# A change to a kernel

A Trainium2 kernel in Tile. Each change is traced through the code before it is run; then its result is given, and at the end why.

## The inputs

From the reference program:

~~~python
D_MODEL = 1024
BATCH = 1
SEQ = 512
DEPTH = 2
CHUNK = 64
Q_BLOCK = 128
PLE_DIM = 256
RMS_EPS = 1e-6
SSM_GROUP_CH = 16
SSM_GROUPS = 16
SSM_WIDTH = SSM_GROUPS * SSM_GROUP_CH
SSM_STATE = 64
FOX_HEADS = 4
FOX_HEAD_DIM = 64
MLA_HEADS = 4
MLA_NOPE_DIM = 64
MLA_ROPE_DIM = 32
MLA_V_DIM = 64
MLA_Q_LORA = 192
MLA_KV_LORA = 128
ROPE_BASE = 10000.0
CHK_HEADS = 4
CHK_HEAD_DIM = 64
LEFT_CHUNKS = 8
REL_CLIP = 256
N_BRANCHES = 4
BRANCH_WIDTH = 256
IN_SIZES = (SSM_WIDTH,
            FOX_HEADS * FOX_HEAD_DIM, FOX_HEADS * FOX_HEAD_DIM, FOX_HEADS * FOX_HEAD_DIM, FOX_HEADS,
            MLA_Q_LORA, MLA_KV_LORA, MLA_ROPE_DIM,
            CHK_HEADS * CHK_HEAD_DIM, CHK_HEADS * CHK_HEAD_DIM, CHK_HEADS * CHK_HEAD_DIM)
D_IN = sum(IN_SIZES)
D_FF = 2816
N_EXPERTS = 8
TOP_K = 2
D_FF_EXPERT = 1408
MOE_BLOCK = 256
N_DENSE = (DEPTH + 1) // 2
N_MOE = DEPTH // 2
kernel_name = "hybrid_streaming_encoder_block"
~~~

The reference program's inputs, by name, type and shape:

~~~text
x: float32 [1, 512, 1024]
p: float32 [2, 1, 512, 256]
positions: int32 [1, 512]
w_in: float32 [2, 1024, 2148]
ssm_a_re: float32 [2, 16, 64]
ssm_a_im: float32 [2, 16, 64]
ssm_log_dt: float32 [2, 16]
ssm_b_re: float32 [2, 16, 64, 16]
ssm_b_im: float32 [2, 16, 64, 16]
ssm_c_re: float32 [2, 16, 16, 64]
ssm_c_im: float32 [2, 16, 16, 64]
ssm_d: float32 [2, 16, 16]
ssm_w_glu: float32 [2, 256, 256]
fox_b_f: float32 [2, 4]
mla_g_q: float32 [2, 192]
mla_w_uq: float32 [2, 192, 384]
mla_g_kv: float32 [2, 128]
mla_w_ukv: float32 [2, 128, 512]
chk_rel_bias: float32 [2, 4, 513]
w_branch: float32 [2, 4, 256, 1024]
w_gate: float32 [2, 4, 1024, 1024]
b_gate: float32 [2, 4, 1024]
w_o: float32 [2, 1024, 1024]
g_mix: float32 [2, 1024]
g_ffn: float32 [2, 1024]
ffn_w1: float32 [1, 1024, 2816]
ffn_w3: float32 [1, 1024, 2816]
ffn_w2: float32 [1, 2816, 1024]
moe_w_router: float32 [1, 1024, 8]
moe_b_router: float32 [1, 8]
moe_w1: float32 [1, 8, 1024, 1408]
moe_w3: float32 [1, 8, 1024, 1408]
moe_w2: float32 [1, 8, 1408, 1024]
g_ple: float32 [2, 1024]
ple_w_gate: float32 [2, 1024, 1024]
ple_w_up: float32 [2, 256, 1024]
g_final: float32 [1024]
~~~

## The kernel

This version passes the check below. Parts that the changes do not touch are left out, as marked.

~~~python
import math
from contextlib import ExitStack
import numpy as np
import concourse.bass as bass
import concourse.tile as tile
from concourse import mybir
from concourse._compat import with_exitstack
F = mybir.dt.float32
FR = mybir.dt.float32r
BF = mybir.dt.bfloat16
I32 = mybir.dt.int32
AF = mybir.ActivationFunctionType
OP = mybir.AluOpType
AX = mybir.AxisListType
PSUM = bass.MemoryType.PSUM
DRAM = bass.MemoryType.DRAM
D = 1024
S = 512
NT = 4
NK = 8
LAYERS = 2
FF = 2816
FE = 1408
NE = 8
EPS = 1e-6
NEG = -1.0e30
TWO_PI = 2.0 * math.pi
C1 = 6.28125
C2 = float(np.float32(np.floor((TWO_PI - C1) * 2.0 ** 19) / 2.0 ** 19))
# ... lines 30 to 37 stand in the diff
    act = nc.scalar.activation
    tt = nc.vector.tensor_tensor
    ts = nc.vector.tensor_scalar
    stt = nc.vector.scalar_tensor_tensor
    gts = nc.gpsimd.tensor_scalar
    gtt = nc.gpsimd.tensor_tensor
    mm = nc.tensor.matmul
    def new_pool(name, bufs=1, space=None, side="left"):
        if space is None:
            return tc.tile_pool(name=name, bufs=bufs, side=side, reuse_waits="tile")
        return tc.tile_pool(name=name, bufs=bufs, space=space)
    def pool(name, bufs, space=None):
        return ctx.enter_context(new_pool(name, bufs, space))
    const = pool("const", 1)
    stat = pool("stat", 1)
    wp = pool("wp", 4)
    tmp = pool("tmp", 2)
    small = pool("small", 2)
    pa = pool("pa", 4, PSUM)
    pb = pool("pb", 4, PSUM)
    dr = pool("dr", 1, DRAM)
    def bank_a():
        return pa.tile([128, 512], F, name="a", tag="a")
    def bank_b():
        return pb.tile([128, 512], F, name="b", tag="b")
    X = []
    for t in range(NT):
# ... lines 65 to 71 stand in the diff
    sgn = cst[:, 385:386]
    qa_a, qa_b = cst[:, 386:387], cst[:, 387:388]
    ka_a, ka_b = cst[:, 388:389], cst[:, 389:390]
    iota8 = cst[:, 392:400]
    rev8 = cst[:, 400:408]
# ... lines 77 to 82 stand in the diff
        raw = p.tile([128, slot], F, name="wraw", tag=tag + "raw", bufs=raw_bufs)
        hi = p.tile([128, slot], FR, name="whi", tag=tag + "hi", bufs=bufs)
        lo = p.tile([128, slot], FR, name="wlo", tag=tag + "lo", bufs=bufs)
        r = raw[:, :n]
        if len(src.shape) == 3:
            r = r.rearrange("p (a b) -> p a b", a=src.shape[1])
        nc.sync.dma_start(out=r, in_=src)
        act(hi[:, :n], raw[:, :n], AF.Copy)
        tt(out=lo[:, :n], in0=raw[:, :n], in1=hi[:, :n].bitcast(F), op=OP.subtract)
        h, l = hi[:, :n], lo[:, :n]
        if len(shape) == 3:
            h = h.rearrange("p (a b) -> p a b", a=shape[1])
            l = l.rearrange("p (a b) -> p a b", a=shape[1])
        if len(shape) == 4:
            h = h.rearrange("p (a b c) -> p a b c", a=shape[1], b=shape[2])
            l = l.rearrange("p (a b c) -> p a b c", a=shape[1], b=shape[2])
        return h, l
    def at(w, *i):
        return w[0][i], w[1][i]
    ALL = slice(None)
    def mm3(o, a, b, start, stop):
        mm(o, a[0], b[0], start=start, stop=False)
        mm(o, a[0], b[1], start=False, stop=False)
        mm(o, a[1], b[0], start=False, stop=stop)
    def split(ps, hi, lo, scale=None):
        if scale is None:
            act(hi, ps, AF.Copy)
            tt(out=lo, in0=ps, in1=hi.bitcast(F), op=OP.subtract)
        else:
            act(hi, ps, AF.Copy, scale=scale)
            stt(lo, ps, scale, hi.bitcast(F), op0=OP.mult, op1=OP.subtract)
# ... lines 114 to 118 left out
    def norm_rows(t, gb, xn):
        ss = small.tile([128, 1], F, name="ss", tag="ss", bufs=4)
        act(xn, X[t], AF.Square, accum_out=ss)
        r = rstd_of(ss, 1, D)
        stt(xn, X[t], r[:, 0:1], gb, op0=OP.mult, op1=OP.mult)
    def gain_rows(src, np_):
        gb = np_.tile([128, D], F, name="gb", tag="gb", bufs=1)
        nc.sync.dma_start(out=gb, in_=src.to_broadcast([128, D]))
        return gb
    def to_T(xn, t, hT):
        for h in range(2):
            ps = bank_b()
            for k in range(4):
                nc.tensor.transpose(ps[:, k * 128:(k + 1) * 128],
                                    xn[:, (4 * h + k) * 128:(4 * h + k + 1) * 128], ident)
            p3 = ps.rearrange("p (k q) -> p k q", k=4)
# ... lines 135 to 153 left out
        ts(n, n, MAGIC, None, op0=OP.subtract)
# ... lines 155 to 167 left out
    def setup():
# ... lines 169 to 188 left out
        with new_pool("sp", side="right") as sp:
# ... lines 190 to 193 left out
            def T(nm):
                return sp.tile(sh3, F, name=nm)
            dt, mag, th, sn, cs, t1, t2, den, nr = (T("s" + str(i)) for i in range(9))
# ... lines 197 to 231 left out
    def s5_prep(l, h):
        hs = slice(4 * h, 4 * h + 4)
        with new_pool("s5p", side="right") as p:
# ... lines 235 to 292 left out
            e1 = p.tile([128, 4, 64], F, name="e1", tag="bz")
# ... lines 294 to 398 left out
        ps = bank_a()
# ... lines 400 to 413 left out
    def rows_t(chunks, nper, width, hT, nk, consume, **kw):
        ws = [load(chunks(c), [128, min(nper, nk - c * nper), width], **kw) for c in range((nk + nper - 1) // nper)]
# ... lines 416 to 422 left out
    def residual(h):
        def f(t, ps):
            xs = X[t][:, h * 512:(h + 1) * 512]
            tt(out=xs, in0=xs, in1=ps, op=OP.add)
        return f
    def attention(ap, kind, qT, kT, V, vh, yps, a, T):
        for b in range(4):
# ... lines 430 to 438 left out
            src = s
            if kind == "chk":
                sb = ap.tile([128, S], F, name="sb", tag="sb", bufs=2)
                tt(out=sb[:, :n], in0=s[:, :n], in1=T[:, S - n:S], op=OP.add)
                src = sb
# ... lines 444 to 459 left out
    def mixer(l, first):
        with ExitStack() as mx_stack:
# ... lines 462 to 467 left out
            A = [ab.tile([128, S], F, name=f"A{m}") for m in range(NK)]
# ... lines 469 to 473 left out
            def gates(bi, dst):
                g = []
                for m in range(NK):
# ... lines 477 to 480 left out
                    t_ = dst(m)
# ... lines 482 to 484 left out
            def product(bi, yT, g, first):
                for m in range(NK):
                    if m % 4 == 0:
                        wb = load(I["w_branch"][l, bi, m // 4], [128, 2, 512])
# ... lines 489 to 574 left out
            def unit_chk(pr, V, yT):
# ... lines 576 to 584 left out
                for a in range(2):
                    h = 2 * pr + a
                    T = ap.tile([128, S], F, name="T", tag="T", bufs=2)
# ... lines 588 to 609 left out
            def unit_mla(pr, V, yT):
                qs = [qk_tile(f"mq{a}") for a in range(2)]
                ks = [qk_tile(f"mk{a}") for a in range(2)]
                sc = 96.0 ** -0.5
                for i in range(2):
                    ps = bank_a()
                    ws = slice((2 * i + pr) * 128, (2 * i + pr) * 128 + 128)
# ... lines 617 to 646 left out
            def ring(m):
# ... lines 648 to 677 left out
    def ffn(l):
        with new_pool("hp") as hp, ExitStack() as fs:
            hT = norm_T(I["g_ffn"][l:l + 1, :], hp)
            fp = fs.enter_context(new_pool("ffn"))
            for half in range(2):
                G = []
                for f in range(11):
                    fi = half * 11 + f
                    pss = []
                    for w_ in ("ffn_w1", "ffn_w3"):
# ... lines 688 to 693 left out
                        pss.append(ps)
                    t_ = fp.tile([128, S], F, name="t", tag="t", bufs=2)
                    act(t_, pss[0], AF.Silu)
                    tt(out=t_, in0=t_, in1=pss[1], op=OP.mult)
                    g = (fp.tile([128, S], FR, name="g_hi", bufs=12), fp.tile([128, S], FR, name="g_lo", bufs=12))
                    split(t_, g[0], g[1])
                    G.append(g)
                def dn(ps, f, t, w):
                    q = slice(t * 128, (t + 1) * 128)
                    mm3(ps, at(G[f], ALL, q), at(w, ALL, f % 2, ALL), start=(f == 0), stop=(f == 10))
                def src(h, f):
                    return I["ffn_w2"][half, h, :, f:f + min(2, 11 - f), :]
                for h in range(2):
                    if half == 0 or h == 0:
                        pss = [bank_b() for _ in range(NT)]
                        for f in range(11):
                            if f % 2 == 0:
                                w = load(src(h, f), [128, min(2, 11 - f), 512])
# ... lines 712 to 715 left out
                    else:
                        ws = [load(src(h, f), [128, min(2, 11 - f), 512], pool=fp, bufs=6) for f in range(0, 11, 2)]
                        for t in range(NT):
                            ps = bank_b()
                            for f in range(11):
                                dn(ps, f, t, ws[f // 2])
                            residual(h)(t, ps)
    def ple(l):
        with new_pool("hp") as hp, ExitStack() as fs:
            hT = norm_T(I["g_ple"][l:l + 1, :], hp)
            pp = fs.enter_context(new_pool("ple"))
            U = pp.tile([128, NT, D], F, name="U")
            pT = load(I["pT"][l], [128, 2, S])
            for h in range(2):
                w = load(I["ple_w_up"][l, h], [128, 2, 512])
                for t in range(NT):
                    q = slice(t * 128, (t + 1) * 128)
                    ps = bank_a()
                    for k in range(2):
                        mm3(ps, at(pT, ALL, k, q), at(w, ALL, k, ALL), start=(k == 0), stop=(k == 1))
                    act(U[:, t, h * 512:(h + 1) * 512], ps, AF.Copy, scale=0.5)
            def con(h):
                def f(t, ps):
                    t_ = pp.tile([128, S], F, name="t", tag="t", bufs=3)
                    act(t_, ps, AF.Tanh, scale=0.5)
                    stt(t_, t_, 1.0, U[:, t, h * 512:(h + 1) * 512], op0=OP.add, op1=OP.mult)
                    xs = X[t][:, h * 512:(h + 1) * 512]
                    tt(out=xs, in0=xs, in1=t_, op=OP.add)
# ... lines 744 to 760 stand in the diff
            return rt.tile([128, NT, NE], F, name=nm)
        def T2(nm):
            return rt.tile([128, NT], F, name=nm)
        def bt(a):
# ... lines 765 to 776 stand in the diff
            hT = norm_T(I["g_ffn"][l:l + 1, :], hp, rows_out=hd)
            w = load(I["moe_w_router"], [128, NK, NE])
            ps = bank_a()
            for k in range(NK):
                mm3(ps[0:8], at(w, ALL, k, ALL), at(hT, ALL, k, ALL), start=(k == 0), stop=(k == NK - 1))
        lgT = rt.tile([8, S], F, name="lgT")
        nc.vector.tensor_copy(lgT, ps[0:8])
        ps = bank_a()
        for t in range(NT):
# ... lines 786 to 792 stand in the diff
            fi = T2(f"fi{i}")
            nc.vector.tensor_reduce(out=m_, in_=L, axis=AX.X, op=OP.max)
            tt(out=o_, in0=L, in1=bt(m_), op=OP.is_equal)
            tt(out=o_, in0=o_, in1=be(rev8), op=OP.mult)
            nc.vector.tensor_reduce(out=fi, in_=o_, axis=AX.X, op=OP.max)
            tt(out=o_, in0=be(rev8), in1=bt(fi), op=OP.is_equal)
            if i == 0:
                stt(L, o_, -3.0e38, L, op0=OP.mult, op1=OP.add)
            oh.append(o_)
            mv.append(m_)
        sel = rt.tile([128, NT, NE], BF, name="sel")
        tt(out=sel, in0=oh[0], in1=oh[1], op=OP.add)
        ps = bank_b()
        for t in range(NT):
            o = ps[:, t * 8:(t + 1) * 8]
            for u in range(t):
                mm(o, onesm_b, sel[:, u, :], start=(u == 0), stop=False)
            mm(o, tri_b, sel[:, t, :], start=(t == 0), stop=True)
        for t in range(NT):
            mm(ps[:, 32:40], onesm_b, sel[:, t, :], start=(t == 0), stop=(t == NT - 1))
        pc = rt.tile([128, 40], F, name="pc")
# ... lines 814 to 875 stand in the diff
        ts(g1, g2, 1.0, None, op0=OP.add)
# ... lines 877 to 1012 stand in the diff
        stack.close()
    def dump(i):
        if dbg is not None:
            for t in range(NT):
                nc.sync.dma_start(out=dbg[i, t * 128:(t + 1) * 128, :], in_=X[t])
    def final():
        with new_pool("fin") as fp:
            gb = gain_rows(I["g_final"], fp)
            for t in range(NT):
                xn = fp.tile([128, D], F, name="xn", bufs=2)
                norm_rows(t, gb, xn)
                nc.sync.dma_start(out=out[t * 128:(t + 1) * 128, :], in_=xn)
    stop = I.get("_stop", 99)
    n = 0
    for l in range(LAYERS):
        for fn in ((lambda: mixer(l, l == 0)), (lambda: ffn(l) if l % 2 == 0 else moe(l // 2, l)), (lambda: ple(l))):
            if n >= stop:
                break
            fn()
            dump(n)
            n += 1
            if n == 1:
                clear_rows()
    final()
def layout(inp):
    f = {k: np.asarray(v) for k, v in inp.items()}
    L = LAYERS
    o = {}
    C = np.ascontiguousarray
    o["x"] = C(f["x"].reshape(S, D))
    o["pT"] = C(f["p"].reshape(L, S, 2, 128).transpose(0, 3, 2, 1)).reshape(L, 128, 1024)
    o["positions"] = C(f["positions"].reshape(1, S))
    w = f["w_in"]
    cols = [w[..., 0:256], w[..., 256:512], w[..., 512:768], w[..., 1380:1636], w[..., 1636:1892]]
    wt = np.concatenate(cols, axis=-1)
    o["w_in_T"] = C(wt.reshape(L, 8, 128, 10, 128).transpose(0, 3, 2, 1, 4)).reshape(L, 10, 128, 1024)
    tk = w[..., 1024:1380]
    o["w_in_tk"] = C(tk.reshape(L, 4, 2, 128, 356).transpose(0, 1, 3, 2, 4)).reshape(L, 4, 128, 712)
    vv = np.stack([w[..., 768:1024], w[..., 1892:2148]], axis=1)
    o["w_in_v"] = C(vv.reshape(L, 2, 2, 4, 128, 256).transpose(0, 1, 2, 4, 3, 5)).reshape(L, 2, 2, 128, 1024)
    def st(a):
        return a.reshape(L, 8, 2, 64)
    are = st(f["ssm_a_re"]).transpose(0, 2, 3, 1).reshape(L, 128, 8)
    aim = st(f["ssm_a_im"]).transpose(0, 2, 3, 1).reshape(L, 128, 8)
    ldt = st(np.repeat(f["ssm_log_dt"][:, :, None], 64, axis=2)).transpose(0, 2, 3, 1).reshape(L, 128, 8)
    o["ssm_par"] = C(np.stack([are, aim, ldt], axis=2))
    bz = np.zeros((L, 2, 64, 2, 8, 2, 16), np.float32)
    cz = np.zeros((L, 2, 64, 2, 8, 2, 16), np.float32)
    for c, (b, cc) in enumerate(((f["ssm_b_re"], f["ssm_c_re"]), (f["ssm_b_im"], f["ssm_c_im"]))):
        b = b.reshape(L, 8, 2, 64, 16)
        cc = cc.reshape(L, 8, 2, 16, 64)
# ... lines 1064 to 1066 left out
    o["ssm_b"] = C(bz.reshape(L, 128, 2, 8, 32))
    o["ssm_c"] = C(cz.reshape(L, 128, 2, 8, 32))
    d = f["ssm_d"].reshape(L, 8, 32).transpose(0, 2, 1)
    o["ssm_dz"] = C(np.tile(d, (1, 4, 1)))
    o["ssm_w_glu"] = f["ssm_w_glu"]
    o["fox_b_f"] = f["fox_b_f"]
    o["mla_g"] = C(np.concatenate([f["mla_g_q"], f["mla_g_kv"]], axis=1))
    uq = f["mla_w_uq"].reshape(L, 192, 4, 96)
    nope = uq[..., :64]
    pe = uq[..., 64:]
    sw = np.concatenate([pe[..., 16:], pe[..., :16]], axis=-1)
    parts = [nope[:, :, 0:2].reshape(L, 192, 128), nope[:, :, 2:4].reshape(L, 192, 128)]
    for pr in range(2):
        a = pe[:, :, 2 * pr:2 * pr + 2].reshape(L, 192, 64)
        b = sw[:, :, 2 * pr:2 * pr + 2].reshape(L, 192, 64)
        parts.append(np.concatenate([a, b], axis=-1))
    uq = np.concatenate(parts, axis=-1)
    uqp = np.zeros((L, 256, 512), np.float32)
    uqp[:, :192] = uq
    o["mla_w_uq"] = C(uqp.reshape(L, 2, 128, 512).transpose(0, 2, 1, 3))
    ukv = f["mla_w_ukv"].reshape(L, 128, 4, 128)
    o["mla_w_ukv"] = C(np.concatenate([ukv[..., :64].reshape(L, 128, 256), ukv[..., 64:].reshape(L, 128, 256)], axis=-1))
    p_ = np.arange(128)[:, None]
    j_ = np.arange(512)[None, :]
    idx = np.clip(p_ + 384 - j_, -256, 256) + 256
    o["chk_T"] = C(f["chk_rel_bias"][:, :, idx])
    o["w_gate"] = C(f["w_gate"].reshape(L, 4, 8, 128, 8, 128).transpose(0, 1, 4, 3, 2, 5)).reshape(L, 4, 8, 128, 1024)
    o["b_gate"] = C(f["b_gate"].reshape(L, 4, 8, 128).transpose(0, 3, 1, 2))
    o["w_branch"] = C(f["w_branch"].reshape(L, 4, 2, 128, 2, 512).transpose(0, 1, 4, 3, 2, 5)).reshape(L, 4, 2, 128, 1024)
    def rows(a):
        return C(a.reshape(L, 4, 2, 128, 2, 512).transpose(0, 4, 1, 3, 2, 5)).reshape(L, 2, 4, 128, 1024)
    o["w_o"] = rows(f["w_o"])
    o["ple_w_gate"] = rows(f["ple_w_gate"])
    o["ple_w_up"] = C(f["ple_w_up"].reshape(L, 2, 128, 2, 512).transpose(0, 3, 2, 1, 4)).reshape(L, 2, 128, 1024)
    for nm in ("ffn_w1", "ffn_w3"):
        o[nm] = C(f[nm][0].reshape(8, 128, 22, 128).transpose(2, 1, 0, 3)).reshape(22, 128, 1024)
    o["ffn_w2"] = C(f["ffn_w2"][0].reshape(2, 11, 128, 2, 512).transpose(0, 3, 2, 1, 4))
# ... lines 1104 to 1118 stand in the diff
    c[:, 256:384] = (i[:, None] < i[None, :])
    c[:, 384] = INV_FREQ[(i % 32) % 16]
    c[:, 385] = np.where((i % 32) < 16, -1.0, 1.0)
    even = (i % 32) == 0
    c[:, 386], c[:, 387] = ~even, even
    c[:, 388], c[:, 389] = -even.astype(np.float32), ~even
    c[:, 392:400] = np.arange(8)
    c[:, 400:408] = 8 - np.arange(8)
    c[:, 408:412] = i[:, None] + 128 * np.arange(4)
# ... lines 1128 to 1133 stand in the diff
def kernel(**inputs):
    import concourse.bacc as _bacc
    from concourse.bass_utils import run_bass_kernel_spmd as _run
    nc = _bacc.Bacc("TRN2", target_bir_lowering=False, num_devices=1)
    arrays, aps = {}, {}
    for name, a in layout(inputs).items():
        a = np.ascontiguousarray(a)
        arrays[f"in_{name}"] = a
        aps[name] = nc.dram_tensor(f"in_{name}", a.shape, mybir.dt.from_np(a.dtype), kind="ExternalInput").ap()
    out = nc.dram_tensor("out_0", (S, D), F, kind="ExternalOutput").ap()
    with tile.TileContext(nc) as tc:
        trunk(tc, aps, out)
    r = _run(nc, [arrays], core_ids=[0])
    return np.asarray(r.results[0]["out_0"]).reshape(1, S, D)
~~~

## The check

Each version is built for the chip and then run in the instruction-level simulator with its race detector on. The run must end, and the outputs must be finite and agree with the reference within bounds. A version can fail by a data race, a semaphore race, a deadlock, NaN or inf, wrong values, a read of memory that it has not written, or a refusal by the build. The simulator fills memory that was never written with NaN and refuses most reads of bytes that still belong to an earlier tile. Tile gives a tile its slot at its first write; tiles of one tag take their slots in the order in which the code first writes them, while other ready work may be reordered; a deadlock over slots is found when the kernel is built. The race detector takes semaphore waits and drains, with what follows from them, as order. Queue order serves between TensorE's matmuls and transposes, except in the row-tile case below; on another engine it does not order a compute instruction's write after an earlier compute instruction's read, whatever the distance. It also counts as data races, when nothing orders them, two engines on one PSUM bank and 32-partition quadrant, reads included; two matmuls from different row tiles of one tiling mode into one bank and quadrant; and two Pool instructions in which different Q7 cores both read or both write the same 16 partitions, the cores being counted from each operand's start partition. A wait on an engine's compute instruction covers its earlier compute instructions. Most reads of SBUF or PSUM bytes last written under another tensor's name are refused, padding included.

## Change 1, to the kernel above

~~~diff
--- before.py
+++ after.py
@@ -30,8 +30,9 @@
 C3 = TWO_PI - C1 - C2
 MAGIC = 12582912.0
 PI_LO = 3.1415925
-FCH = [(0, 384), (384, 384), (768, 384), (1152, 256)]
-NI = 20
+FCH = [(0, 512), (512, 512), (1024, 384)]
+NX = 6
+NR = NE * 192 + NX * 128
 @with_exitstack
 def trunk(ctx, tc, I, out, dbg=None):
     nc = tc.nc
@@ -65,7 +66,7 @@
         x_t = stat.tile([128, D], F, name=f"x{t}")
         nc.sync.dma_start(out=x_t, in_=I["x"][t * 128:(t + 1) * 128, :])
         X.append(x_t)
-    cst = const.tile([128, 528], F, name="cst")
+    cst = const.tile([128, 720], F, name="cst")
     nc.sync.dma_start(out=cst, in_=I["consts"])
     ident = cst[:, 0:128]
     invf = cst[:, 384:385]
@@ -77,6 +78,7 @@
     tokid = cst[:, 408:412]
     ones8 = cst[:, 428:436]
     mhalf = cst[:, 492:500]
+    iota192 = cst[:, 528:720]
     def load(src, shape, pool=None, bufs=None, raw_bufs=2, slot=1024, tag="w"):
         n = int(np.prod(shape[1:]))
         p = wp if pool is None else pool
@@ -744,17 +746,17 @@
                 return f
             rows_k(lambda c: I["ple_w_gate"][l, 0, c], 2, 512, hT, NK, con(0))
             rows_t(lambda c: I["ple_w_gate"][l, 1, c], 2, 512, hT, NK, con(1), pool=pp, bufs=4)
-    yd = dr.tile([NI * 128, D], F, name="yd")
+    yd = dr.tile([NR, D], F, name="yd")
     def clear_rows():
         with new_pool("zr", side="right") as zp:
             z = zp.tile([128, D], F, name="z0")
             nc.gpsimd.memset(z, 0.0)
-            for i in range(8, NI):
-                nc.gpsimd.dma_start(out=yd[i * 128:(i + 1) * 128, :], in_=z)
+            for r in range(NE * 128, NR, 128):
+                nc.sync.dma_start(out=yd[r:r + 128, :], in_=z)
     def moe(j, l):
         hd = dr.tile([S, D], F, name="hd")
-        tb = dr.tile([128 * NI, 1], I32, name="tb")
-        ie_d = dr.tile([1, 4], I32, name="ie_d")
+        tb = dr.tile([NR, 1], I32, name="tb")
+        ie_d = dr.tile([1, 8], I32, name="ie_d")
         stack = ExitStack()
         rt = stack.enter_context(new_pool("rt"))
         def T3(nm):
@@ -765,12 +767,14 @@
             return a.unsqueeze(2).to_broadcast([128, NT, NE])
         def be(a):
             return a.unsqueeze(1).to_broadcast([128, NT, NE])
-        zero = rt.tile([128, NI], I32, name="zero")
+        zero = rt.tile([128, NR // 128], I32, name="zero")
         nc.gpsimd.memset(zero, 0)
-        tb2 = tb.rearrange("(p i) o -> p (i o)", p=128)
-        nc.sync.dma_start(out=tb2, in_=zero)
+        nc.sync.dma_start(out=tb.rearrange("(p i) o -> p (i o)", p=128), in_=zero)
         tok_i = rt.tile([128, NT], I32, name="tok_i")
         nc.vector.tensor_copy(tok_i, tokid)
+        tk2 = rt.tile([128, NT, 2], BF, name="tk2")
+        nc.vector.tensor_copy(tk2[:, :, 0], tokid[:, 0:1].to_broadcast([128, NT]))
+        tt(out=tk2[:, :, 1], in0=tokid, in1=tokid[:, 0:1].to_broadcast([128, NT]), op=OP.subtract)
         rb = rt.tile([128, NE], F, name="rb")
         nc.sync.dma_start(out=rb, in_=I["moe_b_router"][j:j + 1, :].to_broadcast([128, NE]))
         with new_pool("hp") as hp:
@@ -786,7 +790,7 @@
             nc.tensor.transpose(ps[:, t * 8:(t + 1) * 8], lgT[:, t * 128:(t + 1) * 128], ident[0:8, 0:8])
         L = T3("L")
         tt(out=L, in0=ps[:, 0:32].rearrange("p (t e) -> p t e", t=NT), in1=be(rb), op=OP.add)
-        oh, mv, w3 = [], [], T3("w3")
+        oh, mv = [], []
         for i in range(2):
             m_ = T2(f"m{i}")
             o_ = T3(f"oh{i}")
@@ -814,62 +818,275 @@
         nc.vector.tensor_copy(pc, ps[:, 0:40])
         pos = pc[:, 0:32].rearrange("p (t e) -> p t e", t=NT)
         cnt = pc[:, 32:40]
+        ief = rt.tile([1, 16], F, name="ief")
+        iei = rt.tile([1, 16], I32, name="iei")
+        nc.vector.tensor_copy(iei[:, 0:8], cnt[0:1])
+        posm = T3("posm")
+        stt(posm, sel, -4096.0, pos, op0=OP.mult, op1=OP.add)
+        TI = rt.tile([128, NE, 2], I32, name="TI")
+        def token_ids(es, ps):
+            for e in es:
+                oh_e = rt.tile([128, NT, 192], BF, name="oh_e", tag="oh_e", bufs=2)
+                for t in range(NT):
+                    ts(oh_e[:, t, :], iota192, posm[:, t, e:e + 1], None, op0=OP.is_equal)
+                for b, (c0, c1) in enumerate(((0, 128), (128, 192))):
+                    for t in range(NT):
+                        mm(ps[0:c1 - c0, e * 4 + 2 * b:e * 4 + 2 * b + 2], oh_e[:, t, c0:c1], tk2[:, t, :],
+                           start=(t == 0), stop=(t == NT - 1))
+            e0, e1 = es[0], es[-1] + 1
+            for b, n in enumerate((128, 64)):
+                p4 = ps[0:n, e0 * 4:e1 * 4].rearrange("p (e b c) -> p e b c", b=2, c=2)
+                tif = rt.tile([128, NE], F, name="tif", tag="tif", bufs=2)
+                nc.vector.tensor_reduce(out=tif[0:n, e0:e1], in_=p4[:, :, b, :], axis=AX.X, op=OP.add)
+                nc.vector.tensor_copy(TI[0:n, e0:e1, b], tif[0:n, e0:e1])
+        p = stack.enter_context(new_pool("moe"))
+        def gather(n, idx, tag):
+            xg = p.tile([n, D], F, name=tag, tag=tag)
+            nc.gpsimd.indirect_dma_start(out=xg, out_offset=None, in_=hd,
+                                         in_offset=bass.IndirectOffsetOnAxis(ap=idx, axis=0))
+            return xg
+        def gathers(e):
+            if e < NE:
+                XG[e] = gather(128, TI[:, e, 0:1], "xa"), gather(64, TI[0:64, e, 1:2], "xb")
+        def pair(shape, nm):
+            return p.tile(shape, FR, name=nm + "_hi"), p.tile(shape, FR, name=nm + "_lo")
+        XG = {}
+        NRING, NRAW, AHEAD = 6, 16, 3
+        ring = [(wp.tile([128, 1024], FR, name="whi", tag="whi"), wp.tile([128, 1024], FR, name="wlo", tag="wlo"))
+                for _ in range(4)]
+        ring += [pair([128, 1024], f"r{i}") for i in range(NRING - 4)]
+        raws = [wp.tile([128, 1024], F, name="wraw", tag="wraw", bufs=2) for _ in range(2)]
+        raws += [p.tile([128, 1024], F, name=f"raw{i}") for i in range(NRAW - 2)]
+        pa_ = [bank_a() for _ in range(4)]
+        pd = [bank_b() for _ in range(2)]
+        pdb, pub = bank_b(), bank_b()
+        heA = [pair([128, NK, 128], f"heA{i}") for i in range(2)]
+        heB = [p.tile([128, NK, 64], F, name=f"heB{i}") for i in range(2)]
+        tA = [p.tile([128, 512], F, name=f"tA{i}") for i in range(2)]
+        tB = [p.tile([128, 512], F, name=f"tB{i}") for i in range(2)]
+        gA = [pair([128, 4, 128], f"gA{i}") for i in range(2)]
+        gB = [p.tile([128, 4, 64], F, name=f"gB{i}") for i in range(2)]
+        SEQ = []
+        for i in (0, 1, 0, 2, 1, 2):
+            up_ = not (i in [x[1] for x in SEQ])
+            if up_:
+                SEQ += [("u", i, k) for k in range(NK)]
+            else:
+                SEQ += [("d", i, f) for f in range(FCH[i][1] // 128)]
+        NP = len(SEQ)
+        def width(n):
+            kind, i, k = SEQ[n % NP]
+            return 2 * FCH[i][1] if kind == "u" else 1024
+        def fetch(n, er=None):
+            kind, i, k = SEQ[n % NP]
+            e = n // NP
+            if kind == "u":
+                a = (I["moe_w13a"], i) if i < 2 else (I["moe_w13b"], 0)
+                src = a[0][e, a[1], k] if er is None else a[0][bass.ds(er, 1), a[1], k].rearrange("o p f -> p (o f)")
+            else:
+                f = FCH[i][0] + k * 128
+                src = I["moe_w2"][e, f:f + 128, :] if er is None else \
+                    I["moe_w2"][bass.ds(er, 1), f:f + 128, :].rearrange("o p f -> p (o f)")
+            nc.sync.dma_start(out=raws[n % NRAW][:, :width(n)], in_=src)
+        def cut(n):
+            w = width(n)
+            raw, (hi, lo) = raws[n % NRAW], ring[n % NRING]
+            act(hi[:, :w], raw[:, :w], AF.Copy)
+            tt(out=lo[:, :w], in0=raw[:, :w], in1=hi[:, :w].bitcast(F), op=OP.subtract)
+        def rows_T(xg, he, banks):
+            n = xg.shape[0]
+            per = 512 // n
+            for h in range(NK // per):
+                for k in range(per):
+                    nc.tensor.transpose(banks[h][:, k * n:(k + 1) * n],
+                                        xg[:, (per * h + k) * 128:(per * h + k + 1) * 128], ident[0:n, 0:n])
+                p3 = banks[h].rearrange("p (k q) -> p k q", k=per)
+                if n == 128:
+                    split(p3, he[0][:, per * h:per * h + per, :], he[1][:, per * h:per * h + per, :])
+                else:
+                    act(he, p3, AF.Copy)
+        def tokens(e):
+            if e < NE:
+                rows_T(XG[e][0], heA[e % 2], (pa_[2], pa_[3]))
+                rows_T(XG[e][1], heB[e % 2], (pa_[1],))
+        def piece(n, b, he):
+            kind, i, k = SEQ[n % NP]
+            hi, lo = ring[n % NRING]
+            raw = raws[n % NRAW]
+            fw = FCH[i][1]
+            if kind == "u":
+                cs = [slice(x * fw, (x + 1) * fw) for x in range(2)]
+                st = he
+                dst = (pa_[2 * (i % 2)][:, :fw], pa_[2 * (i % 2) + 1][:, :fw]) if b == 0 else \
+                    (pub[0:64, :fw], pub[64:128, :fw])
+                first, last = k == 0, k == NK - 1
+            else:
+                cs = [slice(x * 512, (x + 1) * 512) for x in range(2)]
+                st = (gA, gB)[b][i % 2]
+                dst = (pd[0], pd[1]) if b == 0 else (pdb[0:64], pdb[64:128])
+                first, last = i == 0 and k == 0, i == 2 and k == fw // 128 - 1
+            if b == 0:
+                for q, (sa, w) in enumerate(((0, hi), (0, lo), (1, hi))):
+                    for x in range(2):
+                        mm(dst[x], st[sa][:, k, :], w[:, cs[x]], start=first and q == 0, stop=last and q == 2)
+            else:
+                for x in range(2):
+                    mm(dst[x], st[:, k, :], raw[:, cs[x]], start=first, stop=last)
+        def evac(i, b):
+            fw = FCH[i][1]
+            if b == 0:
+                act(tA[i % 2][:, :fw], pa_[2 * (i % 2)][:, :fw], AF.Silu)
+                tt(out=tA[i % 2][:, :fw], in0=tA[i % 2][:, :fw], in1=pa_[2 * (i % 2) + 1][:, :fw], op=OP.mult)
+            else:
+                act(tB[i % 2][64:128, :fw], pub[0:64, :fw], AF.Silu)
+                tt(out=tB[i % 2][0:64, :fw], in0=tB[i % 2][64:128, :fw], in1=pub[64:128, :fw], op=OP.mult)
+        def turn(i, b):
+            nb = FCH[i][1] // 128
+            n, t_, bank, g = ((128, tA, pa_[2 * (i % 2)], gA), (64, tB, pub, gB))[b]
+            g = g[i % 2]
+            for f in range(nb):
+                nc.tensor.transpose(bank[:, f * n:(f + 1) * n], t_[i % 2][0:n, f * 128:(f + 1) * 128], ident[0:n, 0:n])
+            p3 = bank[:, :nb * n].rearrange("p (k q) -> p k q", k=nb)
+            if b == 0:
+                split(p3, g[0][:, 0:nb, :], g[1][:, 0:nb, :])
+            else:
+                act(g[:, 0:nb, :], p3, AF.Copy)
+        def put(rows, b):
+            if b == 0:
+                ye = p.tile([128, D], F, name="ye")
+                act(ye[:, 0:512], pd[0], AF.Copy)
+                nc.vector.tensor_copy(ye[:, 512:1024], pd[1])
+                nc.sync.dma_start(out=rows, in_=ye)
+            else:
+                yb = p.tile([128, 512], F, name="yb")
+                act(yb, pdb, AF.Copy)
+                for h in range(2):
+                    nc.sync.dma_start(out=rows[:, h * 512:(h + 1) * 512], in_=yb[64 * h:64 * h + 64])
+        def expert(e, both, he=None, hb=None, total=NE * NP, base=None, er=None):
+            base = e * NP if base is None else base
+            state = {"a": 0, "b": 0, "cut": 0, "got": 0}
+            def done():
+                while state["cut"] < state["a"]:
+                    n = base + state["cut"] + AHEAD
+                    if n < total:
+                        cut(n)
+                    state["cut"] += 1
+                while state["got"] < state["b" if both else "a"]:
+                    n = base + state["got"] + NRAW
+                    if n < total:
+                        fetch(n, er)
+                    state["got"] += 1
+            def A(j):
+                piece(base + j, 0, he)
+                state["a"] = j + 1
+                if SEQ[j][0] == "u" and SEQ[j][2] == NK - 1:
+                    evac(SEQ[j][1], 0)
+                done()
+            def B(j):
+                if not both:
+                    return
+                piece(base + j, 1, hb)
+                state["b"] = j + 1
+                if SEQ[j][0] == "u" and SEQ[j][2] == NK - 1:
+                    evac(SEQ[j][1], 1)
+                done()
+            def T(i, b):
+                if b == 0 or both:
+                    turn(i, b)
+            for j in range(8):
+                A(j)
+                if j >= 2:
+                    B(j - 2)
+            B(6)
+            B(7)
+            for j in range(8):
+                A(8 + j)
+                if j == 1:
+                    T(0, 0)
+                if j == 2:
+                    T(0, 1)
+                if j >= 4:
+                    B(8 + j - 4)
+            for j in range(4, 8):
+                B(8 + j)
+            for j in range(4):
+                A(16 + j)
+                B(16 + j)
+                if j == 1:
+                    T(1, 0)
+                    T(1, 1)
+            for j in range(8):
+                A(20 + j)
+                if j >= 2:
+                    B(20 + j - 2)
+            B(26)
+            B(27)
+            for j in range(4):
+                A(28 + j)
+                B(28 + j)
+                if j == 1:
+                    T(2, 0)
+                    T(2, 1)
+                if j == 2 and er is None:
+                    tokens(e + 1)
+            for j in range(3):
+                A(32 + j)
+            for j in range(3):
+                B(32 + j)
+            if both:
+                put(yd[NE * 128 + e * 64:NE * 128 + e * 64 + 64, :], 1)
+        for t_ in pa_ + pd + [pdb, pub]:
+            nc.vector.memset(t_[:, 0:1], 0.0)
+        for t_ in tA + tB:
+            nc.gpsimd.memset(t_[:, 0:1], 0.0)
+        for t_ in heB + gB:
+            nc.gpsimd.memset(t_[:, 0, 0:1], 0.0)
+        for pr_ in heA + gA:
+            for t_ in pr_:
+                nc.gpsimd.memset(t_[:, 0, 0:1].bitcast(F), 0.0)
+        token_ids([0], pa_[0])
+        gathers(0)
+        for n in range(NRAW):
+            fetch(n)
+        for n in range(AHEAD):
+            cut(n)
+        token_ids(list(range(1, NE)), pub)
+        cv = [nc.values_load(iei[:, e:e + 1], min_val=0, max_val=S) for e in range(NE)]
+        tokens(0)
         nx = rt.tile([128, NE], F, name="nx")
         inc = rt.tile([128, NE], F, name="inc")
-        base = rt.tile([128, NE], F, name="base")
-        ts(nx, cnt, 256.0, None, op0=OP.is_gt)
-        stt(nx, cnt, 384.0, nx, op0=OP.is_gt, op1=OP.add)
+        ts(nx, cnt, 192.0, None, op0=OP.is_gt)
+        stt(nx, cnt, 320.0, nx, op0=OP.is_gt, op1=OP.add)
+        stt(nx, cnt, 448.0, nx, op0=OP.is_gt, op1=OP.add)
         nc.vector.tensor_tensor_scan(out=inc, data0=ones8, data1=nx, initial=0.0, op0=OP.mult, op1=OP.add)
-        tt(out=base, in0=inc, in1=nx, op=OP.subtract)
-        qd, q2, item, rem, w1_ = T3("qd"), T3("q2"), T3("item"), T3("rem"), T3("w1_")
-        bi = rt.tile([128, NE], F, name="bi")
-        stt(bi, base, 7.0, iota8, op0=OP.add, op1=OP.subtract)
-        ts(q2, pos, 256.0, None, op0=OP.is_ge)
-        ts(qd, pos, 128.0, None, op0=OP.is_ge)
-        ts(item, qd, 8.0, None, op0=OP.mult)
-        tt(out=w1_, in0=q2, in1=be(bi), op=OP.mult)
-        tt(out=item, in0=item, in1=w1_, op=OP.add)
-        tt(out=item, in0=item, in1=be(iota8), op=OP.add)
-        stt(w1_, pos, 384.0, q2, op0=OP.is_ge, op1=OP.add)
-        tt(out=qd, in0=qd, in1=w1_, op=OP.add)
-        stt(w1_, w1_, 1.0, q2, op0=OP.mult, op1=OP.mult)
-        tt(out=item, in0=item, in1=w1_, op=OP.add)
-        stt(rem, qd, -128.0, pos, op0=OP.mult, op1=OP.add)
-        stt(w1_, rem, float(NI), item, op0=OP.mult, op1=OP.add)
-        addr = rt.tile([128, 2, NT], I32, name="addr")
+        c2 = rt.tile([128, NE], F, name="c2")
+        tt(out=c2, in0=inc, in1=nx, op=OP.subtract)
+        stt(c2, c2, 2.0, iota8, op0=OP.mult, op1=OP.subtract)
+        ts(c2, c2, 7.0, 64.0, op0=OP.add, op1=OP.mult)
+        c1 = rt.tile([128, NE], F, name="c1")
+        ts(c1, iota8, -64.0, 896.0, op0=OP.mult, op1=OP.add)
+        w1_, w3 = T3("w1_"), T3("w3")
+        stt(w3, be(iota8), 128.0, pos, op0=OP.mult, op1=OP.add)
+        stt(w1_, pos, 128.0, be(c1), op0=OP.is_ge, op1=OP.mult)
+        tt(out=w3, in0=w3, in1=w1_, op=OP.add)
+        stt(w1_, pos, 192.0, be(c2), op0=OP.is_ge, op1=OP.mult)
+        tt(out=w3, in0=w3, in1=w1_, op=OP.add)
         slot = rt.tile([128, 2, NT], I32, name="slot")
-        def pick(src, dst, nm):
-            for i in range(2):
-                pk = T3(f"pk{nm}{i}")
-                tt(out=pk, in0=src, in1=oh[i], op=OP.mult)
-                fi = T2(f"pf{nm}{i}")
-                nc.vector.tensor_reduce(out=fi, in_=pk, axis=AX.X, op=OP.add)
-                nc.vector.tensor_copy(dst[:, i, :], fi)
-        pick(w1_, addr, "a")
-        scs = []
         for i in range(2):
-            for t in range(NT):
-                sc = nc.gpsimd.indirect_dma_start(
-                    out=tb, out_offset=bass.IndirectOffsetOnAxis(ap=addr[:, i, t:t + 1], axis=0),
-                    in_=tok_i[:, t:t + 1], in_offset=None)
-                for o in scs:
-                    tc.declare_no_dep(sc.ins, o.ins, reason="slots are distinct")
-                scs.append(sc)
-        TI = rt.tile([128, NI], I32, name="TI")
-        nc.sync.dma_start(out=TI, in_=tb2)
-        ief = rt.tile([1, 16], F, name="ief")
-        nc.vector.tensor_copy(ief[:, 0:8], cnt[0:1])
-        ie = rt.tile([1, 4, NE], F, name="ie")
-        tt(out=ie, in0=inc[0:1].unsqueeze(1).to_broadcast([1, 4, NE]),
-           in1=iota8[0:1, 0:4].unsqueeze(2).to_broadcast([1, 4, NE]), op=OP.is_le)
-        nc.vector.tensor_reduce(out=ief[:, 8:12], in_=ie, axis=AX.X, op=OP.add)
-        ts(ief[:, 8:12], ief[:, 8:12], 7.0, None, op0=OP.min)
-        nc.vector.tensor_copy(ief[:, 12:13], inc[0:1, 7:8])
-        iei = rt.tile([1, 16], I32, name="iei")
-        nc.vector.tensor_copy(iei[:, 0:13], ief[:, 0:13])
-        nc.sync.dma_start(out=ie_d, in_=iei[:, 8:12])
-        stt(w3, item, 128.0, rem, op0=OP.mult, op1=OP.add)
-        pick(w3, slot, "s")
+            pk = T3(f"pk{i}")
+            tt(out=pk, in0=w3, in1=oh[i], op=OP.mult)
+            fi = T2(f"pf{i}")
+            nc.vector.tensor_reduce(out=fi, in_=pk, axis=AX.X, op=OP.add)
+            nc.vector.tensor_copy(slot[:, i, :], fi)
+        ie = rt.tile([1, 8, NE], F, name="ie")
+        tt(out=ie, in0=inc[0:1].unsqueeze(1).to_broadcast([1, 8, NE]),
+           in1=iota8[0:1].unsqueeze(2).to_broadcast([1, 8, NE]), op=OP.is_le)
+        nc.vector.tensor_reduce(out=ief[:, 0:8], in_=ie, axis=AX.X, op=OP.add)
+        ts(ief[:, 0:8], ief[:, 0:8], 7.0, None, op0=OP.min)
+        nc.vector.tensor_copy(ief[:, 8:9], inc[0:1, 7:8])
+        iex = rt.tile([1, 16], I32, name="iex")
+        nc.vector.tensor_copy(iex[:, 0:9], ief[:, 0:9])
+        nc.sync.dma_start(out=ie_d, in_=iex[:, 0:8])
         g1, g2 = T2("g1"), T2("g2")
         tt(out=g2, in0=mv[1], in1=mv[0], op=OP.subtract)
         act(g2, g2, AF.Exp)
@@ -877,136 +1094,39 @@
         nc.vector.reciprocal(g1, g1)
         tt(out=g2, in0=g2, in1=g1, op=OP.mult)
         gate = (g1, g2)
-        p = stack.enter_context(new_pool("moe"))
-        def gather(idx):
-            xg = p.tile([128, D], F, name="xg", bufs=2)
-            nc.gpsimd.indirect_dma_start(out=xg, out_offset=None, in_=hd,
-                                         in_offset=bass.IndirectOffsetOnAxis(ap=idx, axis=0))
-            return xg
-        def rows_T(xg, b):
-            he = (p.tile([128, NK, 128], FR, name=f"he_hi{b}", bufs=2 - b),
-                  p.tile([128, NK, 128], FR, name=f"he_lo{b}", bufs=2 - b))
-            for h in range(2):
-                ps = bank_a()
-                for k in range(4):
-                    nc.tensor.transpose(ps[:, k * 128:(k + 1) * 128],
-                                        xg[:, (4 * h + k) * 128:(4 * h + k + 1) * 128], ident)
-                p3 = ps.rearrange("p (k q) -> p k q", k=4)
-                split(p3, he[0][:, 4 * h:4 * h + 4, :], he[1][:, 4 * h:4 * h + 4, :])
-            return he
-        def load13(src, fw):
-            return load(src, [128, 2, 2, fw], pool=p, bufs=6, raw_bufs=2, slot=1536, tag="x")
-        def up(he, ws, fw, b):
-            ps1, ps3 = bank_a(), bank_a()
-            for c in range(4):
-                for a in range(2):
-                    k = 2 * c + a
-                    for x_, ps in enumerate((ps1, ps3)):
-                        mm3(ps[:, :fw], at(he, ALL, k, ALL), at(ws[c], ALL, a, x_, ALL),
-                            start=(k == 0), stop=(k == NK - 1))
-            t_ = p.tile([128, 384], F, name="t", tag=f"t{b}", bufs=2)
-            act(t_[:, :fw], ps1[:, :fw], AF.Silu)
-            tt(out=t_[:, :fw], in0=t_[:, :fw], in1=ps3[:, :fw], op=OP.mult)
-            return t_
-        def turn(t_, fw, b):
-            nb = fw // 128
-            ps = bank_a()
-            for i in range(nb):
-                nc.tensor.transpose(ps[:, i * 128:(i + 1) * 128], t_[:, i * 128:(i + 1) * 128], ident)
-            g = (p.tile([128, 3, 128], FR, name=f"ge_hi{b}", bufs=2 - b), p.tile([128, 3, 128], FR, name=f"ge_lo{b}", bufs=2 - b))
-            split(ps[:, :fw].rearrange("p (k q) -> p k q", k=nb), g[0][:, 0:nb, :], g[1][:, 0:nb, :])
-            return g
-        def down(py, g, ws, i):
-            nb = FCH[i][1] // 128
-            for f in range(nb):
-                for h in range(2):
-                    mm3(py[h], at(g, ALL, f, ALL), at(ws[f], ALL, slice(h * 512, (h + 1) * 512)),
-                        start=(i == 0 and f == 0), stop=(i == 3 and f == nb - 1))
-        def put(py, rows):
-            ye = p.tile([128, D], F, name="ye", bufs=1)
-            act(ye[:, 0:512], py[0], AF.Copy)
-            nc.vector.tensor_copy(ye[:, 512:1024], py[1])
-            nc.sync.dma_start(out=rows, in_=ye)
-        def src13(e, i, c):
-            return I["moe_w13a"][e, i, c] if i < 3 else I["moe_w13b"][e, c]
-        def load2(e, i):
-            f0, fw = FCH[i]
-            return [load(I["moe_w2"][e, f * 128:(f + 1) * 128, :], [128, D]) for f in range(f0 // 128, (f0 + fw) // 128)]
-        steps = [(e, i) for e in range(NE) for i in range(4)]
-        W13, W2, HE, TT, PY, CV, XG = {}, {}, {}, {}, {}, {}, {}
-        def prefetch(s, c):
-            if s < len(steps):
-                e, i = steps[s]
-                W13.setdefault(s, []).append(load13(src13(e, i, c), FCH[i][1]))
-        def tokens(e):
-            if e < NE:
-                xs = [gather(TI[:, e + 8 * b:e + 8 * b + 1]) for b in range(2)]
-                HE[e, 0] = rows_T(xs[0], 0)
-                XG[e] = xs[1]
-        tokens(0)
-        for c in range(2):
-            prefetch(0, c)
-        def back(s, b):
-            e, i = steps[s]
-            g = turn(TT[s, b], FCH[i][1], b)
-            down(PY[e, b], g, W2[s], i)
-            if i == 3:
-                put(PY[e, b], yd[(e + 8 * b) * 128:(e + 8 * b + 1) * 128, :])
-        for s in range(len(steps) + 1):
-            if s < len(steps):
-                e, i = steps[s]
-                fw = FCH[i][1]
-                for c in range(2, 4):
-                    prefetch(s, c)
-                if i == 0:
-                    PY[e, 0] = [bank_b() for _ in range(2)]
-                    HE[e, 1] = rows_T(XG[e], 1)
-                    CV[e] = nc.values_load(iei[:, e:e + 1], min_val=0, max_val=S)
-            if s > 0:
-                W2[s - 1] = load2(*steps[s - 1])
-                back(s - 1, 0)
-            if s < len(steps):
-                TT[s, 0] = up(HE[e, 0], W13[s], fw, 0)
-            for c in range(2):
-                prefetch(s + 1, c)
-            if s > 0 and (s == len(steps) or i == 0):
-                with tc.If(CV[steps[s - 1][0]] > 128):
-                    back(s - 1, 1)
-            if s < len(steps):
-                if i == 0:
-                    PY[e, 1] = [bank_b() for _ in range(2)]
-                with tc.If(CV[e] > 128):
-                    if i > 0:
-                        back(s - 1, 1)
-                    TT[s, 1] = up(HE[e, 1], W13[s], fw, 1)
-                if i == 2:
-                    tokens(e + 1)
-        nex = nc.values_load(iei[:, 12:13], min_val=0, max_val=4)
+        scs = []
+        for i in range(2):
+            for t in range(NT):
+                sc = nc.gpsimd.indirect_dma_start(
+                    out=tb, out_offset=bass.IndirectOffsetOnAxis(ap=slot[:, i, t:t + 1], axis=0),
+                    in_=tok_i[:, t:t + 1], in_offset=None)
+                for o in scs:
+                    tc.declare_no_dep(sc.ins, o.ins, reason="slots are distinct")
+                scs.append(sc)
+        for e in range(NE):
+            gathers(e + 1)
+            with tc.If(cv[e] > 128) as c:
+                expert(e, True, heA[e % 2], heB[e % 2])
+            with c.Else():
+                expert(e, False, heA[e % 2])
+            put(yd[e * 128:(e + 1) * 128, :], 0)
+        nex = nc.values_load(iex[:, 8:9], min_val=0, max_val=NX)
         with tc.For_i(0, nex, 1) as it:
             e1 = p.tile([1, 1], I32, name="e1")
             nc.sync.dma_start(out=e1, in_=ie_d[:, bass.ds(it, 1)])
             er = nc.values_load(e1, engines=[mybir.EngineType.SP], min_val=0, max_val=7)
             ti = p.tile([128, 1], I32, name="ti")
-            nc.sync.dma_start(out=ti, in_=tb2[:, bass.ds(it + 16, 1)])
-            he = rows_T(gather(ti[:, 0:1]), 1)
-            py = [bank_b() for _ in range(2)]
-            for i, (f0, fw) in enumerate(FCH):
-                ws = []
-                for c in range(4):
-                    if i < 3:
-                        a = I["moe_w13a"][bass.ds(er, 1), i, c]
-                    else:
-                        a = I["moe_w13b"][bass.ds(er, 1), c]
-                    ws.append(load13(a.rearrange("o p f -> p (o f)"), fw))
-                t_ = up(he, ws, fw, 1)
-                w2 = [load(I["moe_w2"][bass.ds(er, 1), f * 128:(f + 1) * 128, :].rearrange("o p f -> p (o f)"), [128, D])
-                      for f in range(f0 // 128, (f0 + fw) // 128)]
-                g = turn(t_, fw, 1)
-                down(py, g, w2, i)
-            put(py, yd[bass.ds(it * 128 + 2048, 128), :])
+            nc.sync.dma_start(out=ti, in_=tb[bass.ds(it * 128 + NE * 192, 128), :])
+            rows_T(gather(128, ti[:, 0:1], "xa"), heA[0], (pa_[2], pa_[3]))
+            for n in range(NRAW):
+                fetch(n, er)
+            for n in range(AHEAD):
+                cut(n)
+            expert(0, False, heA[0], total=NP, er=er)
+            put(yd[bass.ds(it * 128 + NE * 192, 128), :], 0)
         for i in range(2):
             for t in range(NT):
-                yg = p.tile([128, D], F, name="yg", tag="xg", bufs=2)
+                yg = p.tile([128, D], F, name="yg", tag=("xa", "ye")[t % 2])
                 nc.gpsimd.indirect_dma_start(out=yg, out_offset=None, in_=yd,
                                              in_offset=bass.IndirectOffsetOnAxis(ap=slot[:, i, t:t + 1], axis=0))
                 stt(X[t], yg, gate[i][:, t:t + 1], X[t], op0=OP.mult, op1=OP.add)
@@ -1104,15 +1224,15 @@
     o["moe_w_router"] = C(f["moe_w_router"][0].reshape(8, 128, 8).transpose(1, 0, 2))
     o["moe_b_router"] = f["moe_b_router"]
     w13 = np.stack([f["moe_w1"][0], f["moe_w3"][0]], axis=2)
-    wa = w13[..., :1152].reshape(NE, 4, 2, 128, 2, 3, 384)
-    o["moe_w13a"] = C(wa.transpose(0, 5, 1, 3, 2, 4, 6)).reshape(NE, 3, 4, 128, 1536)
-    wb = w13[..., 1152:].reshape(NE, 4, 2, 128, 2, 256)
-    o["moe_w13b"] = C(wb.transpose(0, 1, 3, 2, 4, 5)).reshape(NE, 4, 128, 1024)
+    wa = w13[..., :1024].reshape(NE, 8, 128, 2, 2, 512)
+    o["moe_w13a"] = C(wa.transpose(0, 4, 1, 2, 3, 5)).reshape(NE, 2, 8, 128, 1024)
+    wb = w13[..., 1024:].reshape(NE, 8, 128, 2, 1, 384)
+    o["moe_w13b"] = C(wb.transpose(0, 4, 1, 2, 3, 5)).reshape(NE, 1, 8, 128, 768)
     o["moe_w2"] = f["moe_w2"][0]
     for nm in ("g_mix", "g_ffn", "g_ple"):
         o[nm] = f[nm]
     o["g_final"] = C(f["g_final"].reshape(1, D))
-    c = np.zeros((128, 528), np.float32)
+    c = np.zeros((128, 720), np.float32)
     i = np.arange(128)
     c[:, 0:128] = np.eye(128)
     c[:, 128:256] = (i[None, :] > i[:, None])
@@ -1128,6 +1248,7 @@
     c[:, 412:428] = np.arange(16)
     c[:, 428:492] = 1.0
     c[:, 492:500] = -0.5
+    c[:, 528:720] = np.arange(192) - 4096
     o["consts"] = c
     return o
 INV_FREQ = np.power(10000.0, -np.arange(0, 32, 2) / 32.0).astype(np.float32)
~~~

### Trace

1. The hunks in order.
   - `FCH` becomes 512/512/384; `NX = 6`, `NR = 8*192 + 6*128 = 2304`.
   - `cst` widens to 720 columns; `iota192 = cst[:, 528:720]`.
   - `yd` becomes [2304, 1024]; `clear_rows` zeroes rows 1024 to 2303 on the sync queue; `tb` has 2304 rows, `ie_d` 8 columns.
   - `zero` is [128, 18]; `tk2` (BF) holds the split token id.
   - `w3` moves to a later line.
   - The large hunk: token ids by one-hot matmul into `TI`; fixed rings (`raws` 16, `ring` 6), eight PSUM banks held, `heA/heB/tA/tB/gA/gB`, `SEQ`, `expert`; new slot arithmetic.
   - The back half: `cv` loads, an If/Else per expert, a dynamic loop for extra blocks, `yg` in tags `xa`/`ye`.
   - `layout`: `moe_w13a` [8,2,8,128,1024], `moe_w13b` [8,1,8,128,768], `iota192` = arange(192) - 4096.

2. Layout. `w13[..., :1024].reshape(NE, 8, 128, 2, 2, 512)` is (e,k,p,w,i,f); `transpose(0, 4, 1, 2, 3, 5)` gives (e,i,k,p,w,f). `fetch` reads `a[0][e, a[1], k]`, a [128,1024] block with w1 first; `cs` cuts at `fw`. For i=2 the width is 768, and `a[1]` is 0, matching the size-1 axis. The down rows reach 1024 + 3*128 = 1408.

3. Token ids. For a selected token `posm = pos - 4096`, equal to one entry of `iota192` if pos < 192; unselected ones have posm >= 0 and match nothing. `tk2` holds p (0 to 127) and 128t, both exact in bf16. The product is [M,2] at columns e*4+2b; `p4` with b=2, c=2 sums c. Empty positions give token 0, a valid row. Rows 64 to 127 of `TI[:, e, 1]` are never written: are they read? Only `TI[0:64, e, 1:2]` is gathered.

4. Accumulation bits in that bank. Each of the groups b=0, b=1 and the next expert starts only after the previous group's t=3 matmul. A `first_mm` clears bits and not data, as the Trainium skill's PSUM page states, so finished sums survive. The reduce follows all of them.

5. Slots. For 128 <= pos < 192: 128e + pos + 896 - 64e = 1024 + 64e + (pos-128), the row of the b block. For pos >= 192 add 64(2*base - e + 7): 1344 + 128*base + pos = 1536 + 128*base + (pos-192). Thresholds 192, 320, 448 give the block counts. With 1024 assignments, 449+321+193 = 963 makes 6 blocks; six blocks of any mix need at least 898, and a seventh needs at least 1091 (449+449+193). So `NX = 6` holds, and `NR` covers the rows.

6. `SEQ` offsets: u0 at 0, u1 at 8, d0 at 16, u2 at 20, d1 at 28, d2 at 32; NP = 35. These match `expert`'s constants 8, 16, 20, 28, 32.

7. Ring. Initially `cut(0..2)`. After A(0), cut(3); after A(3), cut(6) overwrites ring[0], whose reader A(0) has been issued. Middle: after A(20), cut(23) takes ring[5], last read by A(17). Last: after A(34), cut(base+37) is the next expert's piece 2. Both branches end with three cuts and sixteen fetches ahead, so If and Else leave the same static state; the next n = 35 continues at ring[5], raws[3].

8. Raw slots with the lagging B. Fetch n+16 runs only once B(n) is issued, and cut(n) came earlier. Does a cut run ahead of its fetch? At A(15), B has reached 10, so fetches reach 26 and cut(18) has data. For the last expert `n < total` stops both. In the dynamic loop, total = 35 with base 0 restarts the indices.

9. Banks. u0 uses pa_0/1, u1 pa_2/3, u2 pa_0/1. T(0,0) transposes into pa_0 after evac(0,0); T(1,0) into pa_2 after evac(1,0). `tokens(e+1)` takes pa_2, pa_3, pa_1 in d1, after evac(2,0) read pa_1 and the T(1,0) split read pa_2. `pub`: T(0,1) falls at j=2, B(8) at j=4; T(1,1) falls after B(15), B(20) later. `gA[0]` and `gB[0]` are rewritten by T(2,·) after the d0 pieces 16 to 19.

10. Two groups open in one bank: `pub[0:64]` with `pub[64:128]`, and `pdb` likewise, with start set on both. The zero region is bank x quadrants written, so the halves (quadrants 0-1 and 2-3) are independent. They are different column tiles over all 128 rows, and the skill's PSUM page allows those in one bank. `pd` is two banks, started only at i=0, k=0.

11. Operands. `act(tB[64:128], pub[0:64])` shifts partitions by 64, both starts on quadrants. `tt(out=tB[0:64], in0=tB[64:128], in1=pub[64:128])` has one PSUM input and one SBUF input, so it is no instruction with two SBUF inputs in different quadrants. ACT and DVE touch different quadrants of `pub` and are ordered through `tB`. B's matmuls take `heB`/`gB` and `raw`, all F; A's take FR with FR. PSUM pieces are at most 512 fp32. The K=64 transposes into `pub` and pa_1 use `ident[0:64, 0:64]` and are separated from the full-row matmuls by the evacuations.

12. Slot order. `ring` takes all four whi/wlo slots and `raws` both wraw slots; no other `load` runs later in `moe`. All eight banks are held, with no later `bank_a`/`bank_b` there. The earlier `ps` tiles end with `L` and `pc`, which depend on nothing held. Are ring[3..5] first written inside the If a problem? They are written by cut(3..5) in whichever branch runs. The old occupants (earlier weights, `hp` tiles) were consumed on the way to the counts, which the branch reads through `cv`. The passing kernel too first wrote `TT[s, 1]` inside an If. The builder's exact treatment is not printed. `xa`, `xb` for e+1 follow the readers `tokens(e)` of the previous expert.

13. Space in the moe pool, KiB per partition: raws 56, r 16, heA 16, heB 4, tA+tB 8, gA 8, gB 2, xa+xb 8, ye 4, yb 2: 124. The old pool: x 84, xg 8, he 24, t 6, ge 9, ye 4: 135. `cst` adds 0.75 and `rt` about 3 for `oh_e`, so the total does not grow.

14. DRAM. Rows e*128 are written by `put` for every e; b rows are either cleared or written, extra rows likewise. `tb` is zeroed, then scattered at distinct slots, and the loop reads 128 rows from 1536 + 128*it. `yd` accesses are tile-tracked, so gathers follow the puts.

15. Remaining risk. `nc.gpsimd.memset(t_[:, 0, 0:1].bitcast(F), 0.0)` writes F into FR tiles later used by matmuls, though `split` rewrites those bytes as FR before each read. The eight live `cv` values need registers on every engine; the limit is not shown. Neither gives a traced failure.

16. Weighing: ring, bank, slot and index counts all agree. The riskiest new access is the pair of open groups in `pub`/`pdb`, closed by the quadrant split `(pub[0:64, :fw], pub[64:128, :fw])`. Next come the ring writes in the branches, closed by the equal end state. The forecast is a pass, with a build refusal or a branch-related race as the leftover.

Verdict before the run: it passes the check (chance of passing: 75 in 100).

### Result

The version passed the check.

## Why change 1 passed

A near version deadlocked:

~~~text
DeadlockException: Deadlock detected!
Tile wraw_20031 (needed by I-20034, InstDMACopy from kernel.py::91) is waiting for a slot of tag 'wraw' (without tag= or offset=, a tile's tag is its name) of pool 'wp' (bufs=2); all of that tag's slots are held by wraw_11431, wraw_11432.
Tile b_11491 (needed by I-11497, InstMatmult from kernel.py::835) is waiting for a slot of tag 'b' (without tag= or offset=, a tile's tag is its name) of pool 'pb' (bufs=4); all of that tag's slots are held by b_11439, b_11440, b_11441, b_11442.
[cut]
~~~

From that version to this one (the hunks that bear on the fault; 9 others are left out):

~~~diff
--- before.py
+++ after.py
@@ -825,6 +825,5 @@
         stt(posm, sel, -4096.0, pos, op0=OP.mult, op1=OP.add)
         TI = rt.tile([128, NE, 2], I32, name="TI")
-        def token_ids(es):
-            ps = bank_b()
+        def token_ids(es, ps):
             for e in es:
                 oh_e = rt.tile([128, NT, 192], BF, name="oh_e", tag="oh_e", bufs=2)
@@ -1024,12 +1040,16 @@
         for t_ in tA + tB:
             nc.gpsimd.memset(t_[:, 0:1], 0.0)
-        for pr_ in heA + heB + gA + gB:
+        for t_ in heB + gB:
+            nc.gpsimd.memset(t_[:, 0, 0:1], 0.0)
+        for pr_ in heA + gA:
             for t_ in pr_:
                 nc.gpsimd.memset(t_[:, 0, 0:1].bitcast(F), 0.0)
-        token_ids([0])
+        token_ids([0], pa_[0])
         gathers(0)
-        for n in range(NRING):
-            weights(n)
-        token_ids(list(range(1, NE)))
+        for n in range(NRAW):
+            fetch(n)
+        for n in range(AHEAD):
+            cut(n)
+        token_ids(list(range(1, NE)), pub)
         cv = [nc.values_load(iei[:, e:e + 1], min_val=0, max_val=S) for e in range(NE)]
         tokens(0)
~~~

Where it could most easily have broken is the PSUM slots. `pa_` takes all four `a` banks; `pd`, `pdb` and `pub` take all four `b` banks. `nc.vector.memset(t_[:, 0:1], 0.0)` writes each of the eight before `token_ids([0], pa_[0])`, and later pieces, evacuations and puts still use them. A ninth bank tile could therefore get no slot.

The near version's `token_ids(es)` began with `ps = bank_b()`. Its message shows that tile: `b_11491`, needed by matmul I-11497, with `b_11439` to `b_11442` in all four slots; those are likely `pd`, `pdb` and `pub`. They cannot be released before the experts run, and the experts need the ids in `TI` that this matmul feeds. The `wraw_20031` entry is likely a later `load` stuck behind `raws`, a consequence. The deciding rule, a slot taken at first write and held until the tile's accessors are done, comes from Tile and the message.

Here `token_ids(es, ps)` borrows `pa_[0]` and then `pub`, banks already held. Each borrow ends with its reduce into `tif`, ahead in the code of `piece` 0 and of the first B piece. Elsewhere both branches leave three cuts and sixteen fetches ahead, so the static indices agree, and seven extra blocks would need 1091 of 1024 assignments.

On a chip. No chip run of this version is shown, and a pass in the simulator leaves that open.

The trace in hindsight. The forecast was right. Step 12 decided it: "All eight banks are held, with no later bank_a/bank_b there" is exactly what the near version broke. Step 16 ranked the open groups in `pub` and `pdb` as riskiest instead.

Step 8 is false in one place: "Fetch n+16 runs only once B(n) is issued". `state["b" if both else "a"]` lets it follow A(n) in the Else branch and the dynamic loop; there no B piece reads the raw slot, so the order still holds.

The result settles, for build and simulator, step 12's first writes inside the If and step 15's `bitcast(F)` memsets and eight live `cv` values. Step 12's branch argument rested on builder treatment that is not printed.

To carry over. When a change keeps every PSUM bank as a long-lived tile, check that no helper called after their first writes still takes a fresh bank of the same tag for a result that the held tiles' remaining work needs; it can borrow a held bank while that bank is idle.
